# A change to a kernel

A Trainium2 kernel in Tile for eight cores. Each change is traced through the code before it is run; then its result is given, and at the end why.

## The inputs

From the reference program:

~~~python
D_MODEL = 1024
BATCH = 1
SEQ = 128
DEPTH = 1
DEC_BATCH = 1
DEC_SEQ = 1024
PAST_LEN = 256
GRID_W = 64
W_A = 256
W_B = 256
W_C = 512
HEAD_C = 64
H_C = W_C // HEAD_C
D_MIX = W_A + W_B + W_C
CONV_A = 3
CONV_B = 31
LORA_W = 64
LORA_A = 64
N_DIR = 2
OFF_B = 4 * W_A
OFF_C = OFF_B + 3 * W_B
SHIFT_W = 3 * W_C + N_DIR * LORA_W + N_DIR * LORA_A
OFF_G = OFF_C + SHIFT_W
D_IN = OFF_G + W_C
RMS_EPS = 1e-6
LN_EPS = 1e-5
GN_EPS = 64e-5
kernel_name = "hybrid_conv_rwkv7_flow_step"
_drawn_inputs = setup_float32
def setup_float32(seed: int = 0) -> dict:
    key = jax.random.key(0)
    ks = jax.random.split(key, 32)
    nrm = lambda i, shape, s: jax.random.normal(ks[i], shape, jnp.float32) * s
    L = DEPTH
    return {
        'x_prompt': nrm(0, (BATCH, SEQ, D_MODEL), 1.0),
        'x_sample': nrm(1, (DEC_BATCH, DEC_SEQ, D_MODEL), 1.0),
        'c': nrm(2, (DEC_BATCH, D_MODEL), 1.0),
        'state_rwkv': nrm(3, (DEC_BATCH, DEPTH, N_DIR, H_C, HEAD_C, HEAD_C), 0.3),
        'c_ctx': nrm(4, (D_MODEL,), 1.0),
        'ada_w': nrm(5, (L, D_MODEL, 3 * D_MODEL), 0.5 * D_MODEL ** -0.5),
        'ada_b': nrm(6, (L, 3 * D_MODEL), 0.02),
        'g_pre': 1.0 + nrm(7, (L, D_MODEL), 0.05),
        'g_post': 1.0 + nrm(8, (L, D_MODEL), 0.05),
        'w_in': nrm(9, (L, D_MODEL, D_IN), D_MODEL ** -0.5),
        'conv_a': nrm(10, (L, CONV_A, W_A), CONV_A ** -0.5),
        'conv_b': nrm(11, (L, CONV_B, W_B), CONV_B ** -0.5),
        'conv_b_bias': nrm(12, (L, W_B), 0.02),
        'ln_b_g': 1.0 + nrm(13, (L, W_B), 0.05),
        'ln_b_b': nrm(14, (L, W_B), 0.02),
        'mu': jax.random.uniform(ks[15], (L, SHIFT_W), jnp.float32, 0.1, 0.9),
        'w0': jax.random.uniform(ks[16], (L, N_DIR, W_C), jnp.float32, -4.0, 1.0),
        'w2': nrm(17, (L, N_DIR, LORA_W, W_C), 0.1 * LORA_W ** -0.5),
        'a0': nrm(18, (L, N_DIR, W_C), 0.5),
        'a2': nrm(19, (L, N_DIR, LORA_A, W_C), 0.1 * LORA_A ** -0.5),
        'k_k': 0.85 + nrm(20, (L, W_C), 0.05),
        'k_a': 1.0 + nrm(21, (L, W_C), 0.05),
        'r_k': nrm(22, (L, H_C, HEAD_C), 0.1),
        'gn_g': 1.0 + nrm(23, (L, W_C), 0.05),
        'gn_b': nrm(24, (L, W_C), 0.02),
        'w_out': nrm(25, (L, D_MIX, D_MODEL), D_MIX ** -0.5),
    }
def setup_float32(seed=0):
    import zlib
    import numpy as np
    out = dict(_drawn_inputs(seed))
    spreads = {}
    factors = {'state_rwkv': 7.734,
     'g_post': 3.986,
     'conv_b_bias': 8.0,
     'ln_b_g': 8.0,
     'ln_b_b': 49.869,
     'w2': 4.072,
     'gn_g': 5.306,
     'gn_b': 24.182}
    for name, (base, spread) in spreads.items():
        noise = np.random.default_rng([zlib.crc32(name.encode()), seed]).standard_normal(out[name].shape)
        drawn = base * np.exp(spread * noise) if base else spread * noise
        out[name] = __import__('jax').numpy.asarray(drawn.astype(out[name].dtype))
    for name, factor in factors.items():
        out[name] = (out[name] * factor).astype(out[name].dtype)
    return out
def setup_inputs():
    return {k: jnp.asarray(v).astype(jnp.bfloat16) for k, v in setup_float32(0).items()}
~~~

## The kernel

This version passes the check below. Parts that the changes do not touch are left out, as marked.

~~~python
import contextlib
from concourse import mybir
import concourse.bass as bass
from concourse.libnrt import PhysicalAddress
from concourse.replica_groups import get_dma_mask_from_physical, logical_to_physical_core_id
BF = mybir.dt.bfloat16
F32 = mybir.dt.float32
ALU = mybir.AluOpType
ACTF = mybir.ActivationFunctionType
AX = mybir.AxisListType
ALL = ("core_a", "core_b", "hbm")
GROUPS = [list(range(8))]
NT = 9
TOK = NT * 128
# ... lines 15 to 37 left out
C_L, C_R, C_K, C_V, C_G, C_A, C_B = 0, 32, 96, 160, 224, 288, 416
B_RK, B_LO, B_VG, B_XA, B_U1, NB = 0, 1, 2, 3, 7, 10
P_KK, P_KA, P_RK, P_A0, P_MRK, P_MV, P_ML, P_CBB, P_LG, P_LB, P_CA, P_CB, P_GPOST, NP = (
    0, 1, 2, 3, 4, 5, 6, 0, 1, 2, 3, 6, 35, 43)
W_LT, W_QB, W_BN, W_MT, W_QK, W_L, W_KN, NW = 0, 64, 128, 192, 256, 320, 384, 448
def kernel(tc, ins, outs):
# ... lines 44 to 50 left out
    ):
# ... lines 52 to 60 left out
        def ps2(shape, dt=F32):
            return psp2.tile(shape, dt, tag="b2", name="psb2")
        def ps1(shape, dt=F32):
            return psp1.tile(shape, dt, tag="b1", name="psb1")
        def tmp(shape, name, dt=BF):
            return wk.tile(shape, dt, tag="tmp", name=name, bufs=11)
        V, S, G, T = nc.vector, nc.scalar, nc.gpsimd, nc.tensor
        scope("loads")
        p16, p32, p64 = pid * 16, pid * 32, pid * 64
        man = tc.manual_schedule()
# ... lines 71 to 82 left out
        W = wk.tile([128, 8, 512], BF, tag="w0", name="W")
# ... lines 84 to 103 left out
        prow2 = cst.tile([NP, 128], BF, name="prow2")
        V.memset(prow[:], 0.0)
        V.memset(prow2[:], 0.0)
        def pload(row, src, shape3, n=1, pr=prow):
# ... lines 108 to 120 left out
        w0r = cst.tile([1, 128], BF, name="w0r")
        W2 = cst.tile([128, 128], BF, name="W2")
        A2 = cst.tile([128, 128], BF, name="A2")
        scope("constants")
        ident = cst.tile([128, 128], BF, name="ident")
        G.memset(ident[:], 1.0)
        G.affine_select(out=ident[:], in_=ident[:], compare_op=ALU.is_equal, fill=0.0, base=0,
                        pattern=[[-1, 128]], channel_multiplier=1)
        ada = cst.tile([128, 8, 6], F32, name="ada")
        LL = wk.tile([128, 2, 4, 290], BF, name="LL")
# ... lines 131 to 133 left out
        blk = tc.collective(replica_groups=GROUPS, shared_outs=[ada[:], hT[0][:], hT[1][:], LL[:], sta[:]], sems=5)
# ... lines 135 to 141 left out
        ones = cst.tile([128, 128], BF, name="ones")
# ... lines 143 to 149 left out
        G4 = cst.tile([128, 4], BF, name="G4")
# ... lines 151 to 199 left out
        def keep_warm(n):
            p = ps2([128, 2, 512])
            for i in range(n):
                T.matmul(p[:, 0, :], lhsT=ident[:], rhs=xr[:, 0:512], start=True, stop=True)
        pts = [ps1([128, 4, 144], BF) for i in range(2)]
        for i in range(2):
            for k in range(4):
                T.transpose(pts[i][:, k, 0:128], xn[:, 512 * i + 128 * k:512 * i + 128 * k + 128], ident[:])
            for k in range(4):
                T.transpose(pts[i][:, k, 128:144], xnp[:, 512 * i + 128 * k:512 * i + 128 * k + 128], ident[0:16, 0:16])
            if i == 0:
                V.tensor_copy(hl[0][:], pts[0][:])
            else:
                S.copy(hl[1][:], pts[1][:])
        scope("ada")
        adp = ps2([128, 3, 2])
        for n in range(3):
# ... lines 217 to 219 left out
            T.matmul(adp[:, n, :], lhsT=adb[:, 128 * n:128 * n + 128], rhs=ones[0:1, 0:2], start=False, stop=True)
# ... lines 221 to 229 left out
        col.wait_inc(col.sems[2], inc, acquire=[ada[:]])
        for i in range(2):
            col.wait_inc(col.sems[i], incs[i], acquire=[hT[i][:]])
        adv = ada[:].rearrange("p r (n m) -> p (r n) m", m=2)
        def hx(k, lo, hi, a, b):
            return hT[k // 4][:, lo:hi, k % 4, a:b]
# ... lines 236 to 241 stand in the diff
        for g in range(4):
            V.tensor_scalar(I4[32 * g:32 * g + 32, :], ident[32 * g:32 * g + 32, 32 * g:32 * g + 32], 0.5, None, op0=ALU.mult)
        nc.sync.dma_start(out=w0r[:].rearrange("o (a b) -> o a b", a=2), in_=ins["w0"][0:1])
        for d in range(2):
            nc.sync.dma_start(out=W2[64 * d:64 * d + 64, 64 * d:64 * d + 64], in_=ins["w2"][0, d])
            nc.sync.dma_start(out=A2[64 * d:64 * d + 64, 64 * d:64 * d + 64], in_=ins["a2"][0, d])
        wload(C_V, 2816, 1, 512, p64, 64)
        wload(C_G, 3584, 1, 512, p64, 64)
        wload(C_A, 0, 4, 256, p32, 32)
        wload(C_B, 1024, 3, 256, p32, 32)
        pload(P_CBB, rep(ins["conv_b_bias"][0:1, :], 4), (4, 32), 1, prow2)
        pload(P_LG, rep(ins["ln_b_g"][0:1, :], 4), (4, 32), 1, prow2)
        pload(P_LB, rep(ins["ln_b_b"][0:1, :], 4), (4, 32), 1, prow2)
        pload(P_CA, rep(ins["conv_a"][0], 4), (4, 32), 3, prow2)
        for j in range(4):
            n = 29 if j < 3 else 28
            nc.sync.dma_start(out=prow2[P_CB:P_CB + n, 32 * j:32 * j + 32], in_=ins["conv_b"][0, j:j + n, :])
        nc.sync.dma_start(out=prow2[P_GPOST:P_GPOST + 8, :], in_=ins["g_post"][0, :].rearrange("(k p) -> k p", p=128))
        gng = cst.tile([128, 64], BF, name="gng")
        gnb = cst.tile([128, 64], BF, name="gnb")
        nc.sync.dma_start(out=gng[:], in_=ins["gn_g"][0:1, :].broadcast_to([128, 64]))
        nc.sync.dma_start(out=gnb[:], in_=ins["gn_b"][0:1, :].broadcast_to([128, 64]))
        sti = cst.tile([64, 2, 64], BF, name="sti")
        nc.sync.dma_start(out=sti[:], in_=ins["state_rwkv"][0, 0, :, 0].rearrange("d v k -> v d k"))
        PADW = 1156
        SEG = ((128, 1024, 131), (0, 128, 1))
        zh = tmp([128, PADW], "zh")
        z1 = tmp([128, TOK], "z1")
        zv = tmp([128, PADW], "zv")
        og = [None, wk.tile([128, 8, 512], BF, name="og1")]
# ... lines 272 to 277 left out
        for z in (zh, zv):
            G.memset(z[:, 0:1], 0.0)
            G.memset(z[:, 129:131], 0.0)
            G.memset(z[:, 1155:1156], 0.0)
        for z in (zero[:], Sh[:, 0, :], ci[128][:], ci[32][:], uip[:], ogp[:], stg[:], og[1][:]):
            G.memset(z, 0.0)
        scope("params")
        gpt = ps2([128, 8], BF)
# ... lines 286 to 315 stand in the diff
                if m:
                    V.tensor_scalar(z, z, gs[:, k, 1:2], None, op0=ALU.mult)
                else:
                    S.activation(z, z, ACTF.Copy, scale=gs[:, k, 0:1])
        scope("lora")
        lo_ps = ps1([128, 2, 144])
        pm = ps2([128, 2, 512])
        pp_ = ps1([128, 128])
        def lora(k):
            for g in range(4):
                T.matmul(lo_ps[32 * g:32 * g + 32], lhsT=W[:, k, C_L:C_L + 32],
                         rhs=hx(k, 2 * g, 2 * g + 2, 0, 144), start=(k == 0), stop=(k == 7), tile_position=(0, 32 * g))
        def gemm2(dst, dstp, co, k):
            for h in range(2):
                T.matmul(dst[:, h, :], lhsT=W[:, k, co:co + 128], rhs=hx(k, 4 * h, 4 * h + 4, 0, 128), start=(k == 0), stop=(k == 7))
            T.matmul(dstp, lhsT=W[:, k, co:co + 128], rhs=hx(k, 0, 8, 128, 144), start=(k == 0), stop=(k == 7))
        for k in range(4):
            scale_rows(k)
        V.tensor_copy(shf[:], adv[:, 0:8, :])
# ... lines 335 to 341 stand in the diff
            lora(k)
            gemm2(pm, pp_[:], C_R, k)
        V.tensor_copy(par[:], prt[:])
        for g in range(1, 4):
            V.tensor_copy(par[32 * g:32 * g + 32, P_ML:P_ML + 1], par[0:32, P_ML:P_ML + 1])
        der = cst.tile([128, 12], F32, name="der")
# ... lines 348 to 360 stand in the diff
        for k in range(4, 6):
            gemm2(pm, pp_[:], C_R, k)
        bz1 = cst.tile([128, 2, 2], F32, name="bz1")
        V.tensor_scalar(bz1[:, 0, :], bz[:, B_RK, :], der[:, 0:1], None, op0=ALU.mult)
        V.tensor_scalar(bz1[:, 1, :], bz[:, B_RK, :], der[:, 3:4], None, op0=ALU.mult)
        hp = ps2([128, 4])
        for j, (sh, a, b) in enumerate(((0, 256, 290), (1, 1, 259))):
            for i, c_ in enumerate((a, b)):
# ... lines 369 to 371 left out
        for k in range(6, 8):
            gemm2(pm, pp_[:], C_R, k)
        zm = cst.tile([128, 290], BF, name="zm")
        los = cst.tile([128, 290], BF, name="los")
        V.tensor_scalar(los[:], zl[:, 1:291], der[:, 2:3], None, op0=ALU.mult)
        V.tensor_tensor(zm[:], zl[:, 0:290], zl[:, 2:292], op=ALU.add)
        V.scalar_tensor_tensor(los[:], zm[:], der[:, 5:6], los[:], op0=ALU.mult, op1=ALU.add)
        inc = 0
        for g in range(4):
            inc += col.remote_dma_broadcast_einops(LL[:, :, g, :], los[32 * g:32 * g + 32, :], remote_sem=col.sems[3],
# ... lines 382 to 408 stand in the diff
        V.tensor_tensor(sq[:], kr[0:64, :], kr[0:64, :], op=ALU.mult)
        V.tensor_scalar(der[:, 6:7], par[:, P_KA:P_KA + 1], 0.5, None, op0=ALU.mult)
        V.tensor_scalar(der[:, 7:8], par[:, P_KA:P_KA + 1], -0.5, 1.0, op0=ALU.mult, op1=ALU.add)
        V.tensor_scalar(der[:, 8:9], par[:, P_A0:P_A0 + 1], 0.5, None, op0=ALU.mult)
        scope("decay")
# ... lines 414 to 454 stand in the diff
        zap = wk.tile([32, 4, 128], BF, name="zap")
        pma = {}
        def gemm_a(q):
            if q % 2 == 0:
                pma[q // 2] = ps2([128, 2, 512])
            pv = pma[q // 2][:, q % 2, 0:288].rearrange("p (s j) -> p s j", s=2)
            for k in range(8):
                for g in range(4):
                    T.matmul(pv[32 * g:32 * g + 32], lhsT=W[:, k, C_A + 32 * q:C_A + 32 * q + 32],
                             rhs=hx(k, 2 * g, 2 * g + 2, 0, 144), start=(k == 0), stop=(k == 7), tile_position=(0, 32 * g))
        def evac_a(q):
            s2 = lambda z: z.rearrange("p (s j) -> p s j", s=2)
            pv = pma[q // 2][:, q % 2, 0:288].rearrange("p (s j) -> p s j", s=2)
            S.activation(s2(za[:, q, :]), pv[:, :, 0:128], ACTF.Identity, bias=bz[:, B_XA + q, 1:2])
            S.activation(s2(zpa[:, q, :]), pv[:, :, 128:144], ACTF.Identity, bias=bz[:, B_XA + q, 0:1])
        E = wk.tile([128, NT, 2, 128], BF, name="E")
        E3 = tmp([128, NT, 128], "E3")
        kd = wk.tile([128, TOK], BF, name="kd")
# ... lines 473 to 485 stand in the diff
                for d in range(2):
                    T.matmul(p[64 * d:64 * d + 64, t - t0], lhsT=lgw[:, t, 64 * d:64 * d + 64], rhs=tri[:, d], start=True, stop=True)
            S.activation(E[:, t0:t1], p[:], ACTF.Exp)
            S.activation(E3[:, t0:t1, :], p[:, :, 1, :], ACTF.Exp, scale=-1.0)
# ... lines 490 to 514 stand in the diff
        KdT = wk.tile([128, TOK], BF, name="KdT")
        KKT = tmp([128, TOK], "KKT")
        V.tensor_tensor(bb[:], bb[:], kk[:], op=ALU.mult)
        def scaled(t0, t1):
            v3 = lambda z: z[:].rearrange("p (t j) -> p t j", t=NT)[:, t0:t1]
            c3 = lambda z: z.rearrange("p t (c j) -> p t c j", c=2)
            kr4 = KRT[:].rearrange("p (t c) s j -> p t c s j", t=NT)[:, t0:t1]
            V.tensor_tensor(v3(KKT), v3(kk), E[:, t0:t1, 0, :], op=ALU.mult)
# ... lines 523 to 530 stand in the diff
        gm = wk.tile([128, NT, 2, NW], BF, tag="gm", name="gm")
        X = wk.tile([128, NT, 2, 128], BF, name="X")
        CC = [(t, c) for t in range(3) for c in range(2)]
        U6 = [(j, d, c) for j in range(3) for d in range(2) for c in range(2)]
        bch = lambda m, d: m[:, d, :].unsqueeze(1).broadcast_to([128, 3, m.shape[2]])
        dj = lambda z: z.rearrange("p t d w -> p d t w")
        def turn(tg):
            t0, t1 = TGS[tg]
            p = ps2([128, 3, 3, 128], BF)
            for t in range(t0, t1):
                for j, z in enumerate((KKT, BT, KdT)):
                    T.transpose(p[:, j, t - t0, :], z[:, 128 * t:128 * t + 128], ident[:])
            f = lambda j: p[:, j].rearrange("p t (d c) -> p t d c", d=2)
            S.copy(X[:, t0:t1, :, 0:64], f(0))
            S.activation(gm[:, t0:t1, :, W_BN:W_BN + 64], f(1), ACTF.Copy, scale=-1.0)
            S.copy(gm[:, t0:t1, :, W_KN:W_KN + 64], f(2))
        def gram(tg, which):
            t0, t1 = TGS[tg]
            p = ps2([128, 2, 512])
            if which == 0:
                pl_ = ps2([128, 2, 512])
                pl = pl_[:, :, 0:192].rearrange("p d (t w) -> p d t w", t=3)
            for d in range(2):
                dr = slice(64 * d, 64 * d + 64)
                for (j, c) in CC:
                    g = 2 * (t0 + j) + c
                    q = slice(64 * c, 64 * c + 64)
                    T.matmul(p[q, d, 128 * j:128 * j + 128], lhsT=(BT, KdT)[which][dr, 64 * g:64 * g + 64], rhs=KRT[dr, g],
                             start=True, stop=True, tile_position=(64 * d, 64 * c))
            if which == 0:
                for d in range(2):
                    dr = slice(64 * d, 64 * d + 64)
# ... lines 563 to 574 left out
        def mv(tg):
            t0, t1 = TGS[tg]
            p = ps1([128, 2, 3, 64])
            for (j, d, c) in U6:
                q = slice(64 * c, 64 * c + 64)
                T.matmul(p[q, d, j, :], lhsT=gm[q, t0 + j, d, W_MT:W_MT + 64], rhs=VC[q, t0 + j, :], start=True, stop=True,
                         tile_position=(64 * c, 64 * c))
# ... lines 582 to 584 left out
        for tg, (t0, t1) in enumerate(TGS):
            PZ[tg] = gm[:, t0:t1, :, W_LT:W_LT + 64]
            PT[tg] = gm[:, t0:t1, :, W_L:W_L + 64]
        def mm6(dst, lhs, rhs):
            for (j, d, c) in U6:
                q = slice(64 * c, 64 * c + 64)
                T.matmul(dst[q, d, j, :], lhsT=lhs[q, j, d, :], rhs=rhs[q, j, d, :], start=True, stop=True,
                         tile_position=(64 * c, 64 * c))
        def neu(st, tg, E_=S.copy):
            t0, t1 = TGS[tg]
            pa = ps2([128, 2, 512])
            npt = pz = None
            if st < 5:
                pz = rot.tile([128, 3, 2, 128], BF, tag="pz", name="pz", bufs=7)
                npt = rot.tile([128, 3, 2, 64], BF, tag="npt", name="npt", bufs=7)
            h3 = lambda a, n, w: a[:, 0:n].rearrange("p (d t w) -> p d t w", d=2, w=w)
            if st == 0:
                V.tensor_tensor(pz[:, :, :, 64:128], PZ[tg], I2.unsqueeze(1).unsqueeze(1).broadcast_to([128, 3, 2, 64]), op=ALU.add)
                pp, pt = h3(pa[:, 0], 384, 64), h3(pa[:, 1], 384, 64)
                mm6(pp, PT[tg], PZ[tg])
                mm6(pt, PZ[tg], PT[tg])
                S.copy(dj(pz[:, :, :, 0:64]), pp)
                E_(dj(npt[:]), pt)
            elif st < 4:
                pv = pa[:, :, 0:384].rearrange("p d (t w) -> p d t w", t=3)
                mm6(pv, PT[tg], PZ[tg])
                pb = ps1([128, 2, 3, 64])
                mm6(pb, PZ[tg][:, :, :, 0:64], PT[tg])
                S.copy(dj(pz[:, :, :, 0:64]), pv[:, :, :, 0:64])
                E_(dj(npt[:]), pb[:])
                V.tensor_tensor(dj(pz[:, :, :, 64:128]), pv[:, :, :, 64:128], dj(PZ[tg][:, :, :, 64:128]), op=ALU.add)
            else:
                pp, pt = h3(pa[:, 0], 384, 64), h3(pa[:, 1], 384, 64)
                mm6(pp, PT[tg], PZ[tg][:, :, :, 64:128])
                if st == 4:
                    mm6(pt, PZ[tg][:, :, :, 0:64], PT[tg])
                    E_(dj(npt[:]), pt)
                    V.tensor_tensor(dj(pz[:, :, :, 64:128]), pp, dj(PZ[tg][:, :, :, 64:128]), op=ALU.add)
# ... lines 623 to 636 stand in the diff
            G.tensor_tensor(c0[:, :, 1:w + 1], r3(cg), r3(xa), op=ALU.mult)
            co = wk.tile([n, rows, w], BF, name=f"co{n}")
            c2 = wk.tile([n, rows, w], BF, name=f"cp{n}")
            G.tensor_scalar(co[:], c0[:, :, 0:w], par2[0:n, P_CA:P_CA + 1], None, op0=ALU.mult)
            for i in range(1, 3):
                G.tensor_scalar(c2[:], c0[:, :, i:w + i], par2[0:n, P_CA + i:P_CA + i + 1], None, op0=ALU.mult)
                G.tensor_tensor(co[:], co[:], c2[:], op=ALU.add)
            tg_ = wk.tile([n, rows * w], BF, name=f"tg{n}")
            S.activation(tg_[:], ga, ACTF.Tanh, scale=0.5)
# ... lines 646 to 648 left out
            G.tensor_tensor(tg_[:], tg_[:], co[:].rearrange("p r w -> p (r w)"), op=ALU.mult)
            return tg_
        def finish_a():
            for g in range(4):
                S.copy(zap[:, :, 32 * g:32 * g + 32], zpa[32 * g:32 * g + 32, :, :])
# ... lines 654 to 659 left out
        def gemm_b(q):
            pmb[q] = p = ps1([128, 320])
            pv = p[:].rearrange("p (b j) -> p b j", b=4)
            for k in range(8):
                for g in range(4):
                    e = 80 if g & 1 else 64
                    T.matmul(pv[32 * g:32 * g + 32, :, 0:e], lhsT=W[:, k, C_B + 32 * q:C_B + 32 * q + 32],
                             rhs=hT[k // 4][:, g // 2::2, k % 4, 64 * (g & 1):64 * (g & 1) + e],
                             start=(k == 0), stop=(k == 7), tile_position=(0, 32 * g))
            S.activation(ub[:, q, :].rearrange("p (b j) -> p b j", b=4), pv[:, :, 0:64], ACTF.Identity, bias=bz[:, B_U1 + q, 1:2])
            for e in range(2):
                pr = slice(32 + 64 * e, 64 + 64 * e)
                S.activation(zbp[:, q, :].rearrange("p (s j) -> p s j", s=8)[:, e::2, :], pv[pr, :, 64:80], ACTF.Identity,
                             bias=bz[pr, B_U1 + q, 0:1])
# ... lines 674 to 687 left out
        def conv_b():
            cv = ps1([128, 256])
            for d in (0, 1, -1, 2, -2, 3, -3):
                lo, hi = max(0, -d), 4 - max(0, d)
# ... lines 692 to 715 left out
        def ln_b0():
            V.tensor_reduce(lst[:].rearrange("p a b -> p (a b)"), sta[:].rearrange("p r f -> p f r"), axis=AX.X, op=ALU.add)
            V.tensor_scalar(lst[:], lst[:], 1.0 / 256, None, op0=ALU.mult)
            V.tensor_tensor(lv[:], lst[:, 0, :], lst[:, 0, :], op=ALU.mult)
            V.tensor_tensor(lv[:], lst[:, 1, :], lv[:], op=ALU.subtract)
            V.tensor_scalar(lv[:], lv[:], 0.0, None, op0=ALU.max)
            rsq(lr[:], lv[:], 1e-5, 1.0, 9)
        def ln_b1():
            V.tensor_copy(lrm[:, 0, :], lr[:])
            V.tensor_tensor(lrm[:, 1, :], lr[:], lst[:, 0, :], op=ALU.mult)
            G.tensor_copy(lrx[:], lrm[:].unsqueeze(3).broadcast_to([128, 2, 9, 32]))
        tgb = [wk.tile([n, w], BF, name=f"tgb{n}") for (n, w) in ((128, 256), (32, 128))]
        ggc = cst.tile([128, 2, 8], BF, name="ggc")
        def gate_b2():
            for z, gb in zip(tgb, (ub[:, 2, :], zbp[:, 2, :])):
                S.activation(z[:], gb, ACTF.Tanh, scale=0.5)
                G.tensor_scalar(z[:], z[:], 0.25, 0.25, op0=ALU.mult, op1=ALU.add)
                G.tensor_tensor(z[:], z[:], gb, op=ALU.mult)
            G.tensor_tensor(ggc[:].rearrange("p m k -> p k m"), adv[:, 16:24, :],
                            par2[:, P_GPOST:P_GPOST + 8].unsqueeze(2).broadcast_to([128, 8, 2]), op=ALU.mult)
        bsc = cst.tile([128, NT], F32, name="bsc")
        sg = wk.tile([128, NT, 64], BF, name="sg")
        gsg = wk.tile([128, NT, 64], BF, name="gsg")
        bv = tmp([128, NT, 64], "bv", F32)
        def bonus():
            p = ps1([128, 16])
            for t in range(NT):
                T.matmul(p[:, t:t + 1], lhsT=bon[:, 128 * t:128 * t + 128], rhs=rkb[:], start=True, stop=True)
            S.copy(bsc[:], p[:, 0:NT])
            S.activation(sg[:], VN[:, :, 64:128], ACTF.Tanh, scale=0.5)
        def silu_g():
            G.tensor_scalar(sg[:], sg[:], 0.5, 0.5, op0=ALU.mult, op1=ALU.add)
            G.tensor_tensor(sg[:], sg[:], VN[:, :, 64:128], op=ALU.mult)
            G.tensor_tensor(gsg[:], sg[:], gng[:].unsqueeze(1).broadcast_to([128, NT, 64]), op=ALU.mult)
        def bonus_v():
            G.tensor_tensor(bv[:], VN[:, :, 0:64], bsc[:].unsqueeze(2).broadcast_to([128, NT, 64]), op=ALU.mult)
            G.tensor_tensor(bv[:], bv[:], gnb[:].unsqueeze(1).broadcast_to([128, NT, 64]), op=ALU.add)
# ... lines 753 to 762 stand in the diff
        DVG = cst.tile([128, 2, 128], BF, name="DVG")
        G.tensor_copy(vcs[0:64, 0:1], der[0:64, 1:2])
        G.tensor_copy(vcs[0:64, 1:2], der[0:64, 4:5])
        for j in range(2):
            G.tensor_scalar(DVG[:, j, :], ident[:], vcs[:, j:j + 1], None, op0=ALU.mult)
        CEN = cst.tile([64, 64], BF, name="CEN")
        G.tensor_scalar(CEN[:], ident[0:64, 0:64], -1.0 / 64, None, op0=ALU.add)
# ... lines 770 to 774 left out
        VN = wk.tile([128, NT, 128], BF, name="VN")
        pv1 = ps2([128, 8, 128])
        pv0 = ps1([128, 128])
        for t in range(NT):
            po = 1 if t == 0 else 131 + 128 * (t - 1)
            o = pv0[:] if t == 0 else pv1[:, t - 1, :]
            T.matmul(o, lhsT=zv[:, po:po + 128], rhs=DVG[:, 0, :], start=True, stop=False)
            T.matmul(o, lhsT=zv[:, po - 1:po + 127], rhs=DVG[:, 1, :], start=False, stop=False)
            T.matmul(o, lhsT=zv[:, po + 1:po + 129], rhs=DVG[:, 1, :], start=False, stop=True)
        VC = wk.tile([128, NT, 64], BF, name="VC")
        pvc = ps1([128, 8, 64])
        for t in range(1, NT):
            po = 131 + 128 * (t - 1)
            for i, (dl, j) in enumerate(((0, 0), (-1, 1), (1, 1))):
                T.matmul(pvc[:, t - 1, :], lhsT=zv[0:64, po + dl:po + dl + 128], rhs=DVC[:, j, :], start=(i == 0), stop=(i == 2))
        S.copy(VN[:, 0, :], pv0[:])
        S.copy(VN[:, 1:9, :], pv1[:])
# ... lines 792 to 799 stand in the diff
        for tg in range(3):
            neu(1, tg, V.tensor_copy if tg == 2 else S.copy)
        scope("conv_b")
        conv_b()
        stats_b()
        blk.__exit__(None, None, None)
        scope("turn")
        for tg in range(3):
            gram(tg, 1)
            turn(tg)
            mv(tg)
        scope("neumann")
# ... lines 812 to 819 stand in the diff
        for (wo, q0, nq, base) in ((wo0, 0, 2, 0), (wo0, 2, 2, 256), (wo1, 0, 4, 512)):
            src = ins["w_out"][0, base:base + 128 * nq, :].rearrange("(r q p) n -> r p q n", r=8, q=nq)
# ... lines 822 to 827 stand in the diff
            pv = p[:, :, 0:384].rearrange("p d (t w) -> p d t w", t=3)
# ... lines 829 to 834 stand in the diff
        for (t0, t1) in ((0, 1), (1, 9)):
            p = ps2([128, 2, 8, 64])
            for t in range(t0, t1):
                for c in range(2):
                    for d in range(2):
                        q = slice(64 * c, 64 * c + 64)
                        dr = slice(64 * d, 64 * d + 64)
                        o = p[dr, c, 0 if t == 0 else (t - 1 if d == 0 else 8 - t), :]
                        T.matmul(o, lhsT=gm[q, t, d, W_KN:W_KN + 64], rhs=VC[q, t, :], start=True, stop=False, tile_position=(64 * c, 64 * d))
                        T.matmul(o, lhsT=gm[q, t, d, W_BN:W_BN + 64], rhs=WU[q, t, d, 64:128], start=False, stop=True, tile_position=(64 * c, 64 * d))
            hv = H[:, 2 * t0:2 * t1, :].rearrange("p (i c) k -> p c i k", c=2)
            pv = PC[:, 2 * t0:2 * t1].rearrange("p (i c) -> p c i", c=2)
            n = t1 - t0
            for c in range(2):
                V.tensor_tensor(hv[0:64, c], p[0:64, c, 0:n], pv[0:64, c].unsqueeze(2).broadcast_to([64, n, 64]), op=ALU.mult)
                V.tensor_tensor(hv[64:128, 1 - c], p[64:128, c, 0:n], pv[64:128, 1 - c].unsqueeze(2).broadcast_to([64, n, 64]), op=ALU.mult)
# ... lines 851 to 853 left out
        for (t0, t1) in TGS:
            p = ps2([128, 2, 512])
            pv = p[:, :, 0:384].rearrange("p c (t w) -> p c t w", t=3)
            for c in range(2):
                T.matmul(pv[:, c], lhsT=ident[:], rhs=ZI[:].unsqueeze(1).broadcast_to([128, 3, 128]), start=True, stop=False,
                         skip_group_check=True)
            for (j, d, c) in U6:
                t = t0 + j
                q = slice(64 * c, 64 * c + 64)
                dr = slice(64 * d, 64 * d + 64)
# ... lines 864 to 878 stand in the diff
        p = ps1([128, 64])
        T.matmul(p[:], lhsT=sti[:].rearrange("v d k -> v (d k)"), rhs=CEN[:], start=True, stop=True)
        V.tensor_copy(Sh[:, 2, :], p[:])
        def slot(g):
            return 1 - g if g < 2 else 19 - g
        def local(t, y):
            for d in range(2):
                for c in range(2):
                    q = slice(64 * c, 64 * c + 64)
                    T.matmul(y[q, :], lhsT=gm[q, t, d, W_QK:W_QK + 64], rhs=VC[q, t, :], start=False, stop=False,
                             tile_position=(64 * c, 64 * c), skip_group_check=True)
                    T.matmul(y[q, :], lhsT=gm[q, t, d, W_QB:W_QB + 64], rhs=WU[q, t, d, 64:128], start=False, stop=False,
                             tile_position=(64 * c, 64 * c), skip_group_check=True)
        def read(s):
            for d in range(2):
                g = s if d == 0 else slot(s)
                c = g & 1
                dr = slice(64 * d, 64 * d + 64)
                o = ybank(g // 2)[c ^ d][64 * c:64 * c + 64, :]
                for m in (RhT[dr, g, :], KRT[dr, g, 1, :]):
                    T.matmul(o, lhsT=m, rhs=Sh[dr, s, :], start=False, stop=False,
                             tile_position=(64 * d, 64 * c), skip_group_check=True)
        banks.close()
        bk = banks.enter_context(tc.psum_pool(name="psc", bufs=1))
        def bank(i, shape, dt=F32):
            return bk.tile(shape, dt, tag=f"k{i}", name=f"bank{i}")
        def advance(s, dst):
            p = pscan[:, 64 * (s & 7):64 * (s & 7) + 64]
            for d in range(2):
                g = s if d == 0 else slot(s)
                dr = slice(64 * d, 64 * d + 64)
                T.matmul(p[dr, :], lhsT=GT[dr, g, :], rhs=Sh[dr, s, :], start=True, stop=True, tile_position=(64 * d, 64 * d))
            V.scalar_tensor_tensor(dst, p, PC[:, s:s + 1], H[:, s, :], op0=ALU.mult, op1=ALU.add)
        man = tc.manual_schedule()
# ... lines 913 to 931 left out
        class GN:
# ... lines 933 to 942 left out
            def copy(self):
                S.copy(self.y, self.banks_()[0])
# ... lines 945 to 977 left out
        blk = tc.collective(replica_groups=GROUPS, shared_outs=[YrA[:], YrC[:], YrP[:], stg[:], og[0][:], og[1][:], ogp[:]], sems=8)
# ... lines 979 to 1089 left out
        pp_ = [bank(4 + h, [128, 512]) for h in range(2)]
# ... lines 1091 to 1113 left out
        def to_first(sends):
            for arm in tc.SwitchCoreId([mybir.EngineType.Pool], n=256):
# ... lines 1116 to 1120 left out
                for (o, s_, whole, sem) in sends:
                    col.remote_dma(o(r), s_, remote_sem=col.sems[sem], local_sem=None, pid=dst.pnc, routing_id=dst.rid,
                                   dma_engine_mask=mask(r))
                if r == 0:
                    for (o, s_, whole, sem) in sends:
# ... lines 1126 to 1144 left out
~~~

## The check

Each version is built for the chip and then run in the instruction-level simulator with its race detector on. The run must end, and the outputs must be finite and agree with the reference within bounds. A version can fail by a data race, a semaphore race, a deadlock, NaN or inf, wrong values, a read of memory that it has not written, or a refusal by the build. The simulator fills memory that was never written with NaN and refuses most reads of bytes that still belong to an earlier tile. Tile gives a tile its slot at its first write; tiles of one tag take their slots in the order in which the code first writes them, while other ready work may be reordered; a deadlock over slots is found when the kernel is built. The race detector takes semaphore waits and drains, with what follows from them, as order. Queue order serves between TensorE's matmuls and transposes, except in the row-tile case below; on another engine it does not order a compute instruction's write after an earlier compute instruction's read, whatever the distance. It also counts as data races, when nothing orders them, two engines on one PSUM bank and 32-partition quadrant, reads included; two matmuls from different row tiles of one tiling mode into one bank and quadrant; and two Pool instructions in which different Q7 cores both read or both write the same 16 partitions, the cores being counted from each operand's start partition. A wait on an engine's compute instruction covers its earlier compute instructions. Most reads of SBUF or PSUM bytes last written under another tensor's name are refused, padding included.

## Change 1, to the kernel above

~~~diff
--- before.py
+++ after.py
@@ -236,6 +236,11 @@
         V.tensor_copy(W[0:1, 0, C_V:C_V + 1], hl[1][0:1, 0, 0:1])
         masks(0)
         masks(1)
+        REP = cst.tile([128, 4, 32], BF, name="REP")
+        for g in range(4):
+            q = slice(32 * g, 32 * g + 32)
+            V.tensor_copy(REP[q], ident[q, q].unsqueeze(1).broadcast_to([32, 4, 32]))
+        REP = REP[:].rearrange("p a b -> p (a b)")
         V.tensor_copy(SHF[:, 0, 32:128], ident[:, 0:96])
         V.tensor_copy(SHF[:, 1, 0:96], ident[:, 32:128])
         I4 = cst.tile([128, 32], BF, name="I4")
@@ -286,30 +291,19 @@
         T.transpose(gpt[:], gpre[:], ident[0:8, 0:8])
         gp = cst.tile([128, 8], F32, name="gp")
         V.tensor_copy(gp[:], gpt[:])
-        keep_warm(5)
+        keep_warm(9)
         gs = cst.tile([128, 8, 2], F32, name="gs")
         V.scalar_tensor_tensor(gs[:], adv[:, 8:16, :], 1.0, gp[:].unsqueeze(2).broadcast_to([128, 8, 2]),
                                op0=ALU.add, op1=ALU.mult)
         shf = cst.tile([128, 8, 2], BF, name="shf")
         par = cst.tile([128, 7], F32, name="par")
         bz = cst.tile([128, NB, 2], F32, name="bz")
-        br = cst.tile([2, 512], BF, name="br")
-        def bias(lo, hi, s0, s1, specs):
+        bv_ = cst.tile([128, 4, 2], BF, name="bv_")
+        def bias(co, n):
             p = ps2([128, 2, 512])
-            brp, bzp = p[0:2, 0, :], p[:, 1, 0:2 * NB].rearrange("p (a b) -> p a b", b=2)
-            V.memset(bzp, 0.0)
             for k in range(8):
-                T.matmul(brp[:, lo:hi], lhsT=shf[:, k, :], rhs=W[:, k, lo:hi], start=(k == 0), stop=(k == 7))
-            def first():
-                V.tensor_copy(br[:, lo:hi], brp[:, lo:hi])
-            def second():
-                for slot, co, n, r in specs:
-                    for g in range(r):
-                        T.matmul(bzp[32 * g:32 * g + n, slot, :], lhsT=br[:, co:co + n], rhs=ident[0:2, 0:2],
-                                 start=True, stop=True, tile_position=(0, 32 * g))
-            def third():
-                V.tensor_copy(bz[:, s0:s1, :], bzp[:, s0:s1, :])
-            return first, second, third
+                T.matmul(p[0:n, 0, 0:2], lhsT=W[:, k, co:co + n], rhs=shf[:, k, :], start=(k == 0), stop=(k == 7))
+            return p
         def scale_rows(k):
             for m, (a, b) in enumerate(((128, 144), (0, 128))):
                 z = hx(k, 0, 8, a, b)
@@ -335,7 +329,9 @@
         for k in range(2):
             lora(k)
             gemm2(pm, pp_[:], C_R, k)
-        b1_, b2_, b3_ = bias(0, C_V, 0, 2, [(B_LO, C_L, 32, 4), (B_RK, C_R, 128, 1)])
+        pb1 = bias(C_R, 128)
+        for k in range(8):
+            T.matmul(pb1[0:32, 0, 2:4], lhsT=W[:, k, C_L:C_L + 32], rhs=shf[:, k, :], start=(k == 0), stop=(k == 7))
         prt = ps2([128, 7], BF)
         T.transpose(prt[:], prow[:], ident[0:7, 0:7])
         for k in range(2, 4):
@@ -348,13 +344,14 @@
         V.tensor_scalar(der[:, 0:3], par[:, P_MRK:P_MRK + 3], -1.0, 1.0, op0=ALU.mult, op1=ALU.add)
         V.tensor_scalar(der[:, 3:6], par[:, P_MRK:P_MRK + 3], 0.5, None, op0=ALU.mult)
         scale_rows(4)
-        b1_()
-        b2_()
+        V.tensor_copy(bz[:, B_RK, :], pb1[:, 0, 0:2])
+        V.tensor_copy(bv_[0:32, 0, :], pb1[0:32, 0, 2:4])
+        T.matmul(pb1[:, 1, 0:2], lhsT=REP[0:32, :], rhs=bv_[0:32, 0, :], start=True, stop=True)
         for k in range(4, 8):
             if k > 4:
                 scale_rows(k)
             lora(k)
-        b3_()
+        V.tensor_copy(bz[:, B_LO, :], pb1[:, 1, 0:2])
         zl = cst.tile([128, 292], BF, name="zl")
         S.activation(zl[:, 1:257].rearrange("p (a b) -> p a b", a=2), lo_ps[:, :, 0:128], ACTF.Identity, bias=bz[:, B_LO, 1:2])
         S.activation(zl[:, 259:291].rearrange("p (a b) -> p a b", a=2), lo_ps[:, :, 128:144], ACTF.Identity, bias=bz[:, B_LO, 0:1])
@@ -382,27 +379,23 @@
                                                    repeat="R (a p) f -> S (R p) a f", sizes={"a": 2})
         col.wait_inc(col.sems[3], inc, acquire=[LL[:]])
         scope("rkvg")
-        b1_, b2_, b3_ = bias(C_V, 512, 2, NB, [(B_VG, C_V, 128, 1)] + [(B_XA + q, C_A + 32 * q, 32, 4) for q in range(4)]
-                             + [(B_U1 + q, C_B + 32 * q, 32, 4) for q in range(3)])
+        pb1 = bias(C_V, 128)
         flat = lambda z: z[:].rearrange("p a b -> p (a b)")
         S.activation(z1[:, 128:TOK], flat(pm), ACTF.Identity, scale=der[:, 0:1], bias=bz1[:, 0, 1:2])
         V.tensor_scalar(zh[:, 1:129], pp_[:], der[:, 3:4], bz1[:, 1, 0:1], op0=ALU.mult, op1=ALU.add)
         S.activation(zh[:, 131:1155], flat(pm), ACTF.Identity, scale=der[:, 3:4], bias=bz1[:, 1, 1:2])
         S.activation(z1[:, 0:128], pp_[:], ACTF.Identity, scale=der[:, 0:1], bias=bz1[:, 0, 0:1])
-        b1_()
         pm = ps2([128, 2, 512])
         pp_ = ps1([128, 128])
-        for k in range(7):
+        for k in range(5):
             gemm2(pm, pp_[:], C_V, k)
-            if k == 3:
-                b2_()
         R2 = wk.tile([128, TOK], BF, name="R2")
         K2 = wk.tile([128, TOK], BF, name="K2")
         for (o, ln, po) in SEG:
             V.tensor_tensor(z1[:, o:o + ln], z1[:, o:o + ln], zh[:, po - 1:po - 1 + ln], op=ALU.add)
             V.tensor_tensor(K2[64:128, o:o + ln], z1[64:128, o:o + ln], zh[64:128, po + 1:po + 1 + ln], op=ALU.add)
         V.tensor_copy(K2[0:64, :], K2[64:128, :])
-        b3_()
+        V.tensor_copy(bz[:, B_VG, :], pb1[:, 0, 0:2])
         kr = tmp([128, TOK], "kr")
         V.tensor_scalar(kr[:], K2[:], par[:, P_KK:P_KK + 1], None, op0=ALU.mult)
         sq = tmp([64, TOK], "sq")
@@ -414,41 +407,50 @@
         tl = tmp([128, NT, 128], "tl")
         S.activation(tl[:, 1:9, :].rearrange("p (g t) f -> p g (t f)", g=4), LL[:, 0, :, 0:256], ACTF.Tanh)
         S.activation(tl[:, 0, :].rearrange("p (g f) -> p g f", g=4), LL[:, 0, :, 258:290], ACTF.Tanh)
-        pw = [ps1([128, 1, 128]), ps2([128, 8, 128])]
-        for p in pw[::-1]:
-            for t in range(0, p.shape[1], 4):
-                w = min(4, p.shape[1])
-                T.matmul(p[:, t:t + w, :], lhsT=ones[0:1, :], rhs=w0r[:].unsqueeze(1).broadcast_to([1, w, 128]), start=True, stop=False,
-                         skip_group_check=True)
+        misc = ps1([128, 512])
+        pw0, pa0, kps = misc[:, 0:128], misc[:, 128:256], misc[:, 256:256 + NT]
+        pa1 = ps2([128, 2, 512])
+        pw1 = ps2([128, 8, 128])
+        for z, w in ((pw1[:, 0:4], 4), (pw1[:, 4:8], 4), (pw0.unsqueeze(1), 1)):
+            T.matmul(z, lhsT=ones[0:1, :], rhs=w0r[:].unsqueeze(1).broadcast_to([1, w, 128]), start=True, stop=False,
+                     skip_group_check=True)
+        for h in range(2):
+            T.matmul(pa1[:, h, :], lhsT=A2[:], rhs=LL[:, 1, 2 * h:2 * h + 2, 0:256], start=True, stop=True)
+        T.matmul(pa0, lhsT=A2[:], rhs=LL[:, 1, :, 258:290], start=True, stop=True)
         for t in list(range(1, NT)) + [0]:
-            T.matmul(pw[t > 0][:, max(t - 1, 0), :], lhsT=tl[:, t, :], rhs=W2[:], start=False, stop=True, skip_group_check=True)
-        gemm2(pm, pp_[:], C_V, 7)
+            T.matmul(pw1[:, t - 1, :] if t else pw0, lhsT=tl[:, t, :], rhs=W2[:], start=False, stop=True, skip_group_check=True)
+        for k in range(5, 8):
+            gemm2(pm, pp_[:], C_V, k)
+        for t in range(NT):
+            T.matmul(kps[:, t:t + 1], lhsT=sq[:, 128 * t:128 * t + 128], rhs=ones[0:64, 0:1], start=True, stop=True)
+        ta = tmp([128, TOK], "ta")
         tw = wk.tile([128, NT, 128], F32, tag="e", name="tw")
-        S.activation(tw[:, 1:9], pw[1][:], ACTF.Tanh, scale=0.5)
-        S.activation(tw[:, 0:1], pw[0][:], ACTF.Tanh, scale=0.5)
+        S.activation(ta[:, 128:TOK], flat(pa1), ACTF.Tanh, scale=0.5, bias=der[:, 8:9])
+        S.activation(tw[:, 1:9], pw1[:], ACTF.Tanh, scale=0.5)
+        S.activation(ta[:, 0:128], pa0, ACTF.Tanh, scale=0.5, bias=der[:, 8:9])
+        S.activation(tw[:, 0, :], pw0, ACTF.Tanh, scale=0.5)
+        for i, (a_, b_) in enumerate(((131, 643), (643, 1155))):
+            S.activation(zv[:, a_:b_], pm[:, i, :], ACTF.Identity, bias=bz[:, B_VG, 1:2])
         S.activation(zv[:, 1:129], pp_[:], ACTF.Identity, bias=bz[:, B_VG, 0:1])
         for (o, ln, po) in SEG:
             V.tensor_tensor(R2[0:64, o:o + ln], z1[0:64, o:o + ln], zh[0:64, po + 1:po + 1 + ln], op=ALU.add)
-        kps = ps1([128, 16])
-        for t in range(NT):
-            T.matmul(kps[:, t:t + 1], lhsT=sq[:, 128 * t:128 * t + 128], rhs=ones[0:64, 0:1], start=True, stop=True)
         kss = cst.tile([128, NT], F32, name="kss")
-        V.tensor_copy(kss[:], kps[:, 0:NT])
+        V.tensor_copy(kss[:], kps)
         kri = cst.tile([128, NT], F32, name="kri")
         rsq(kri[:], kss[:], 1e-12, 1.0, NT)
         krb = cst.tile([128, NT], BF, name="krb")
         G.tensor_copy(krb[:], kri[:])
-        ta = tmp([128, TOK], "ta")
-        pa0 = ps1([128, 128])
-        pa1 = ps2([128, 2, 512])
-        for h in range(2):
-            T.matmul(pa1[:, h, :], lhsT=A2[:], rhs=LL[:, 1, 2 * h:2 * h + 2, 0:256], start=True, stop=True)
-        T.matmul(pa0[:], lhsT=A2[:], rhs=LL[:, 1, :, 258:290], start=True, stop=True)
         lgw = tmp([128, NT, 128], "lgw")
-        V.tensor_scalar(lgw[:], tw[:], -0.5 * 0.6065306597126334, -0.5 * 0.6065306597126334, op0=ALU.mult, op1=ALU.add)
-        V.tensor_scalar(zv[:, 131:1155], flat(pm), bz[:, B_VG, 1:2], None, op0=ALU.add)
-        S.activation(ta[:, 128:TOK], flat(pa1), ACTF.Tanh, scale=0.5, bias=der[:, 8:9])
-        S.activation(ta[:, 0:128], pa0[:], ACTF.Tanh, scale=0.5, bias=der[:, 8:9])
+        for s_ in (slice(1, 9), slice(0, 1)):
+            V.tensor_scalar(lgw[:, s_], tw[:, s_], -0.5 * 0.6065306597126334, -0.5 * 0.6065306597126334, op0=ALU.mult, op1=ALU.add)
+        par2 = cst.tile([128, NP], F32, name="par2")
+        Dm = wk.tile([128, 29, 32], BF, name="Dm")
+        def par_late():
+            prt = ps1([128, NP], BF)
+            T.transpose(prt[:], prow2[:], ident[0:NP, 0:NP])
+            V.tensor_copy(par2[:], prt[:])
+            G.tensor_tensor(Dm[:], I4[:].unsqueeze(1).broadcast_to([128, 29, 32]),
+                            par2[:, P_CB:P_CB + 29].unsqueeze(2).broadcast_to([128, 29, 32]), op=ALU.mult)
         Ys = wk.tile([128, 8, 144], BF, name="Ys")
         za = wk.tile([128, 4, 256], BF, name="za")
         zpa = wk.tile([128, 4, 32], BF, name="zpa")
@@ -473,13 +475,7 @@
         bb = tmp([128, TOK], "bb")
         kk = wk.tile([128, TOK], BF, name="kk")
         TGS = ((0, 3), (3, 6), (6, 9))
-        pks = []
-        def pk(tg):
-            t0, t1 = TGS[tg]
-            p = ps1([128, 3, 128])
-            for t in range(t0, t1):
-                T.matmul(p[:, t - t0, :], lhsT=krb[:, t:t + 1].broadcast_to([128, 128]), rhs=ident[:], start=True, stop=True)
-            V.tensor_tensor(kk[:, 128 * t0:128 * t1], kr[:, 128 * t0:128 * t1], p[:].rearrange("p a b -> p (a b)"), op=ALU.mult)
+        pk1 = ps2([128, 8, 128])
         def decay(t0, t1):
             p = (ps1 if t0 == 0 else ps2)([128, t1 - t0, 2, 128])
             for t in range(t0, t1):
@@ -490,25 +486,28 @@
         decay(1, 5)
         decay(5, 9)
         decay(0, 1)
+        par_late()
         V.tensor_scalar(kd[:], ta[:], der[:, 6:7], der[:, 7:8], op0=ALU.mult, op1=ALU.add)
         V.tensor_tensor(kd[:], kd[:], K2[:], op=ALU.mult)
         V.tensor_scalar(bb[:], ta[:], 0.5, 0.5, op0=ALU.mult, op1=ALU.add)
-        for tg in range(3):
-            pk(tg)
-        gemm_a(0)
+        pk0 = ps1([128, 128])
+        for t in list(range(1, NT)) + [0]:
+            T.matmul(pk1[:, t - 1, :] if t else pk0[:], lhsT=krb[:, t:t + 1].broadcast_to([128, 128]), rhs=ident[:], start=True, stop=True)
+        V.tensor_tensor(kk[:, 128:TOK], kr[:, 128:TOK], pk1[:].rearrange("p a b -> p (a b)"), op=ALU.mult)
+        V.tensor_tensor(kk[:, 0:128], kr[:, 0:128], pk0[:], op=ALU.mult)
         pcp = ps1([128, NCH])
         for t in range(NT):
             T.matmul(pcp[0:64, 2 * t:2 * t + 2], lhsT=lgw[:, t, 0:64], rhs=IND[:, 0, :], start=True, stop=True)
             sl = 0 if t == 0 else 18 - 2 * t
             T.matmul(pcp[64:128, sl:sl + 2], lhsT=lgw[:, t, 64:128], rhs=IND[:, 1, :], start=True, stop=True)
         PC = cst.tile([128, NCH], F32, name="PC")
+        S.copy(R2[64:128, :], R2[0:64, :])
         S.activation(PC[:], pcp[:], ACTF.Exp)
-        S.copy(R2[64:128, :], R2[0:64, :])
+        pb1 = bias(C_A, 128)
+        for k in range(8):
+            T.matmul(pb1[0:96, 0, 2:4], lhsT=W[:, k, C_B:C_B + 96], rhs=shf[:, k, :], start=(k == 0), stop=(k == 7))
+        gemm_a(0)
         gemm_a(1)
-        evac_a(0)
-        evac_a(1)
-        gemm_a(2)
-        gemm_a(3)
         scope("scaled")
         KRT = wk.tile([128, NCH, 2, 64], BF, name="KRT")
         BT = wk.tile([128, TOK], BF, name="BT")
@@ -523,8 +522,19 @@
             V.tensor_tensor(v3(BT), v3(bb), E3[:, t0:t1], op=ALU.mult)
             V.tensor_copy(kr4[:, :, :, 0, :], c3(v3(KKT)))
             V.tensor_tensor(kr4[:, :, :, 1, :], c3(v3(R2)), c3(E[:, t0:t1, 1, :]), op=ALU.mult)
+        V.tensor_copy(bv_[:, 2, :], pb1[:, 0, 0:2])
+        V.tensor_copy(bv_[0:96, 3, :], pb1[0:96, 0, 2:4])
+        for q in range(7):
+            j = q % 4
+            T.matmul(pb1[:, 1, 2 * q:2 * q + 2], lhsT=REP[32 * j:32 * j + 32, :], rhs=bv_[32 * j:32 * j + 32, 2 + q // 4, :],
+                     start=True, stop=True, tile_position=(32 * j, 0))
         scaled(0, 5)
+        V.tensor_copy(bz[:, B_XA:NB, :], pb1[:, 1, 0:14].rearrange("p (a b) -> p a b", b=2))
         scaled(5, 9)
+        evac_a(0)
+        evac_a(1)
+        gemm_a(2)
+        gemm_a(3)
         bon = wk.tile([128, TOK], BF, name="bon")
         G.tensor_tensor(bon[:], R2[:], kd[:], op=ALU.mult)
         scope("grams")
@@ -623,14 +633,6 @@
                 else:
                     V.tensor_tensor(dj(Z5[:, t0:t1]), pp, dj(PZ[tg][:, :, :, 64:128]), op=ALU.add)
             PZ[tg], PT[tg] = pz, npt
-        par2 = cst.tile([128, NP], F32, name="par2")
-        Dm = wk.tile([128, 29, 32], BF, name="Dm")
-        def par_late():
-            prt = ps1([128, NP], BF)
-            T.transpose(prt[:], prow2[:], ident[0:NP, 0:NP])
-            V.tensor_copy(par2[:], prt[:])
-            G.tensor_tensor(Dm[:], I4[:].unsqueeze(1).broadcast_to([128, 29, 32]),
-                            par2[:, P_CB:P_CB + 29].unsqueeze(2).broadcast_to([128, 29, 32]), op=ALU.mult)
         def branch_a(n, rows, w, xa, bg, cg, ga):
             c0 = ci[n]
             r3 = lambda a: a.rearrange("p (r w) -> p r w", w=w)
@@ -753,10 +755,10 @@
             G.tensor_tensor(bv[:], bv[:], sg[:], op=ALU.mult)
         evac_a(2)
         evac_a(3)
-        par_late()
         man.__exit__(None, None, None)
         for tg in range(3):
             gram(tg, 0)
+            neu(0, tg, V.tensor_copy)
         V.tensor_tensor(KdT[:].rearrange("p (t j) -> p t j", t=NT), kd[:].rearrange("p (t j) -> p t j", t=NT), E3[:], op=ALU.mult)
         finish_a()
         scope("vn")
@@ -792,8 +794,6 @@
         S.copy(VC[:, 1:9, :], pvc[:])
         G.tensor_copy(VC[:, 0, :], VN[:, 0, 0:64])
         scope("neumann")
-        for tg in range(3):
-            neu(0, tg, V.tensor_copy)
         gemm_b(1)
         gemm_b(0)
         gate_b()
@@ -812,8 +812,7 @@
         for st in range(2, 6):
             for tg in range(3):
                 neu(st, tg, V.tensor_copy if tg == 2 and st < 4 else S.copy)
-        gemm_b(2)
-        gate_b2()
+        ln_b0()
         scope("gate")
         wo0 = wk.tile([128, 4, 1024], BF, tag="hT0", name="wo0")
         wo1 = wk.tile([128, 4, 1024], BF, tag="hT1", name="wo1")
@@ -822,6 +821,8 @@
             for r in range(8):
                 nc.sync.dma_start(out=wo[16 * r:16 * r + 16, q0:q0 + nq, :], in_=src[r])
         scope("mvtx")
+        man = tc.manual_schedule()
+        man.__enter__()
         WU = wk.tile([128, NT, 2, 128], BF, name="WU")
         for (t0, t1) in TGS:
             p = ps2([128, 2, 512])
@@ -829,6 +830,7 @@
             mm6(pv, Z5[:, t0:t1], X[:, t0:t1])
             S.copy(WU[:, t0:t1, 0, :], pv[:, 0])
             V.tensor_copy(WU[:, t0:t1, 1, :], pv[:, 1])
+        ln_b1()
         scope("H")
         H = wk.tile([128, NCH, 64], BF, name="H")
         pcb = lambda z: z.unsqueeze(3).broadcast_to([64, z.shape[1], z.shape[2], 64])
@@ -864,15 +866,12 @@
                 T.matmul(pv[dr, c, j, :], lhsT=WU[q, t, d, 0:64], rhs=gm[q, t, d, W_QB:W_QB + 128], start=False, stop=True,
                          tile_position=(64 * c, 64 * d), skip_group_check=True)
             S.copy(GR[:, 2 * t0:2 * t1, :].rearrange("p (t c) k -> p c t k", c=2), pv)
+        gemm_b(2)
         bonus()
-        ln_b0()
+        gate_b2()
         silu_g()
-        ln_b1()
         bonus_v()
-        man = tc.manual_schedule()
-        man.__enter__()
-        og[0] = wk.tile([128, 8, 512], BF, tag="w0", name="og0")
-        G.memset(og[0][:], 0.0)
+        og[0] = W
         man.__exit__(None, None, None)
         scope("scan")
         Sf = cst.tile([128, 64], BF, name="Sf")
~~~

### Trace

1. Hunks in order.
- REP: new [128,4,32] BF constant, four VectorE copies from `ident`, one per quadrant.
- `keep_warm` 5→9, `bias` rewritten: it writes `p[0:n, 0, 0:2]` of a two-bank tile; `br` and the memset go, `bv_` comes.
- First use: `pb1` holds C_R in columns 0:2, C_L in 2:4, and a REP product in bank 1.
- rkvg: `pb1 = bias(C_V, 128)`; five C_V steps instead of seven before the lora part.
- decay: `misc` [128,512] F32 holds `pw0`, `pa0` and `kps`; `pa1` and `pw1` are b2 tiles; `par_late` moves up.
- `pk1` and `pk0` replace three tiles; `pb1 = bias(C_A, 128)` follows.
- scaled: seven REP matmuls into `pb1[:, 1, ...]` with `tile_position=(32 * j, 0)`.
- `neu(0)`, `gemm_b(2)`, `gate_b2`, `ln_b0`, `ln_b1` move; a manual section starts earlier; `og[0] = W` without a memset.

2. REP: does each quadrant hold the replicated identity? For g=2, `REP[64:96]` takes `ident[64:96, 64:96]` four times. Input and output start in the same quadrant. `REP[0:32,:].T @ bv_[0:32,0,:]` gives output partition 32a+b the value `bv_[b]`, which is the fourfold replication the old `r = 4` loop gave. The arithmetic holds.

3. First `pb1`. Bank 0, columns 0:2 finish with `stop=(k == 7)` before columns 2:4 start. The second group's `start` clears bits, not data, and no later matmul accumulates on columns 0:2. VectorE then reads both, and the product goes to bank 1 in a single matmul on rows 0:32. One row tile only, so no partner collides. `bv_[0:32, 0]` is written by the line before. Closed by those two copies.

4. b2 slots around rkvg. Live: the old `pm`, `pb1`, then the new `pm`. The earlier version already had `pm`, `p` of `bias` and `prt` open together, so three such tiles fit. `pw1` is written before `pa1`; `pb1` is released by `V.tensor_copy(bz[:, B_VG, :], pb1[:, 0, 0:2])`, which stands earlier and depends on z1 and zh, whose readings of the old `pm` also stand earlier. No wait points forward. The buffer counts themselves are in lines left out.

5. `misc` is 512 × 4 = 2048 bytes, one whole bank. Order on TensorE within the manual section:
- `z = pw0.unsqueeze(1)`: `start=True, stop=False`, columns 0:128 get w0, bits set.
- `T.matmul(pa0, lhsT=A2[:], ..., start=True, stop=True)`: columns 128:256, 128 partitions.
- t = 0, last in `list(range(1, NT)) + [0]`: `T.matmul(pw0, lhsT=tl[:, 0, :], rhs=W2[:], start=False, stop=True)`.

Does the middle one disturb the first group? On PSUM the Trainium skill says a first matmul clears the written-bits of the whole 2 KiB bank over every quadrant its output touches, whichever bytes it writes. So columns 0:128 lose their bits while keeping w0 as data. The t = 0 matmul finds clear bits and overwrites. Tile 0 (the prompt's 128 tokens) keeps only the lora product and loses w0. For t = 1 and t = 8, `pw1` has its own banks, two of them with one start each, columns 0:4 and 4:8; no other start falls there, so those sums stand. This is a finding: finite, wrong decay for the prompt, w0 drawn in [-4, 1].

6. `kps` later starts in the same bank, nine times. `pw0` and `pa0` are complete by then and need no bits. The activations that read them follow in code, and pairs of engines on one tensor's bank are ordered by Tile. No further harm.

7. The second REP use. `pb1` from C_A: bank 0, columns 0:2 and 2:4, copied into `bv_[:, 2]` and `bv_[0:96, 3]`. For q = 6, j = 2, slot 3, rows 64:96 are read: written. Then run the loop:
- q = 0: row tile (0,0), K = 32, output `pb1[:, 1, 0:2]`, partitions 0:128.
- q = 1: row tile (32,0), output `pb1[:, 1, 2:4]`, partitions 0:128.
- q = 3: row tile (96,0), columns 6:8.
- q = 4: row tile (0,0) again, columns 8:10; q = 6: row tile (64,0), columns 12:14.

All seven land in bank 1 and all four quadrants, from four row tiles of one tiling mode. Does anything order q = 0 and q = 1? Both take operands from REP and `bv_`, and need only the VectorE copies before them. Their outputs are disjoint columns. TensorE queue order does not serve across row tiles of one tiling mode; the Trainium skill says of PSUM that different row tiles may not access one bank at once, and that two such writes into one bank and quadrant raise a collision, or give silently wrong sums at 1–2 columns. Tile leaves two TensorE writes of one bank to queue order. No VectorE read stands between them; the only reader, `V.tensor_copy(bz[:, B_XA:NB, :], ...)`, comes after `scaled(0, 5)`. The pair is unordered.

8. Is that pattern present elsewhere harmlessly? `gram` writes `p[q, d, ...]` with row 64d, so the row tile selects the bank; `mm6` uses (64c, 64c), so the row tile selects the partitions; H uses row 64c into `p[dr, c]`, again a bank per row tile. The old `bias` used only row 0: `tile_position=(0, 32 * g)`. The new loop alone mixes row tiles in one bank.

9. Remaining places. `par_late` now follows the prow2 loads and I4, and is defined before its use. `neu(0, tg)` after `gram(tg, 0)` uses `gm` slices defined in `PZ` and `PT`; whether I2 precedes is not printed nearby. `og[0] = W`: same shape [128,8,512], the name of the bytes is kept, and columns 0:512 hold finite weights. Which parts are read unreceived is in the lines left out. `gemm_b(2)` still reads W before the collective opens with `og[0][:]` among its shared outputs.

10. Ranking. Two faults are certain. The lost w0 shows only when outputs are compared. The REP matmuls from row tiles 0, 32, 64 and 96 into bank 1 are met by the race detector while the kernel runs. The forecast is a data race, with wrong prompt values behind it.

Verdict before the run: it fails with a data race (chance of passing: 4 in 100).

### Result

The version failed with a data race.

~~~text
concourse.bass_interp.WorkerRaceCondition: Worker process crashed during simulation: 1 (exit code 1), 2 (exit code 1), 3 (exit code 1), 4 (exit code 1), 5 (exit code 1), 6 (exit code 1), 7 (exit code 1), 8 (exit code 1)
Worker 1 raised bass_rust.PsumBankConflict: PSUM bank conflict (core 0): PE WRITE(psb2_707) and the earlier PE WRITE(psb2_707) both use PSUM bank 5, partitions 0-31, and nothing orders them: the earlier instruction is PE instruction #628 and engine PE is only synchronized with PE instructions through #498. PSUM collision: two Tensor Engine matmuls from different row tiles (stationary operands at SBUF partitions 0 and 32, tiling mode 32x128) write the same PSUM bank quadrant (partitions 0-127 and 0-127) without ordering. The PE array runs different row tiles of one tiling mode concurrently; on  [cut]
Prior Instruction I-797 :  PE Matmult wait:S[DVE_88]>=115 out=[dt.float32@psb2_707_set+512:[[1024, 128], [1, 2]]] in=[dt.bfloat16@bv__389_set+4:[[8, 32], [1, 2]], dt.bfloat16@REP_303_set:[[128, 32], [1, 128]]] start_tensor_calc=True stop_tensor_calc=True tile_size=(32, 128) tile_position=(0, 0) ldweights=False  layer=timed_kernel/scaled
Current Instruction I-798 :  PE Matmult out=[dt.float32@psb2_707_set+514:[[1024, 128], [1, 2]]] in=[dt.bfloat16@bv__389_set+260:[[8, 32], [1, 2]], dt.bfloat16@REP_303_set+4096:[[128, 32], [1, 128]]] start_tensor_calc=True stop_tensor_calc=True tile_size=(32, 128) tile_position=(32, 0) ldweights=False  layer=timed_kernel/scaled
Prior Instruction Traceback:
File "kernel.py", line 529, in kernel
T.matmul(pb1[:, 1, 2 * q:2 * q + 2], lhsT=REP[32 * j:32 * j + 32, :], rhs=bv_[32 * j:32 * j + 32, 2 + q // 4, :],
Current Instruction Traceback:
File 
~~~

## Trying a fix

Step 7 found this fault: I-797 and I-798 are its q = 0 and q = 1, from row tiles (0, 0) and (32, 0), both writing psb2_707's second half, PSUM bank 5. Only one row tile may write there. Step 5's lost w0 is mended too, by starting pa0 first.

~~~diff
--- before.py
+++ after.py
@@ -299,5 +299,5 @@
         par = cst.tile([128, 7], F32, name="par")
         bz = cst.tile([128, NB, 2], F32, name="bz")
-        bv_ = cst.tile([128, 4, 2], BF, name="bv_")
+        bv_ = cst.tile([128, 8, 2], BF, name="bv_")
         def bias(co, n):
             p = ps2([128, 2, 512])
@@ -412,4 +412,5 @@
         pa1 = ps2([128, 2, 512])
         pw1 = ps2([128, 8, 128])
+        T.matmul(pa0, lhsT=A2[:], rhs=LL[:, 1, :, 258:290], start=True, stop=True)
         for z, w in ((pw1[:, 0:4], 4), (pw1[:, 4:8], 4), (pw0.unsqueeze(1), 1)):
             T.matmul(z, lhsT=ones[0:1, :], rhs=w0r[:].unsqueeze(1).broadcast_to([1, w, 128]), start=True, stop=False,
@@ -417,5 +418,4 @@
         for h in range(2):
             T.matmul(pa1[:, h, :], lhsT=A2[:], rhs=LL[:, 1, 2 * h:2 * h + 2, 0:256], start=True, stop=True)
-        T.matmul(pa0, lhsT=A2[:], rhs=LL[:, 1, :, 258:290], start=True, stop=True)
         for t in list(range(1, NT)) + [0]:
             T.matmul(pw1[:, t - 1, :] if t else pw0, lhsT=tl[:, t, :], rhs=W2[:], start=False, stop=True, skip_group_check=True)
@@ -523,10 +523,8 @@
             V.tensor_copy(kr4[:, :, :, 0, :], c3(v3(KKT)))
             V.tensor_tensor(kr4[:, :, :, 1, :], c3(v3(R2)), c3(E[:, t0:t1, 1, :]), op=ALU.mult)
-        V.tensor_copy(bv_[:, 2, :], pb1[:, 0, 0:2])
-        V.tensor_copy(bv_[0:96, 3, :], pb1[0:96, 0, 2:4])
         for q in range(7):
-            j = q % 4
-            T.matmul(pb1[:, 1, 2 * q:2 * q + 2], lhsT=REP[32 * j:32 * j + 32, :], rhs=bv_[32 * j:32 * j + 32, 2 + q // 4, :],
-                     start=True, stop=True, tile_position=(32 * j, 0))
+            j, h = q % 4, 2 * (q // 4)
+            V.tensor_copy(bv_[0:32, 1 + q, :], pb1[32 * j:32 * j + 32, 0, h:h + 2])
+        T.matmul(pb1[:, 1, 0:14], lhsT=REP[0:32, :], rhs=bv_[0:32, 1:8, :].rearrange("p a b -> p (a b)"), start=True, stop=True)
         scaled(0, 5)
         V.tensor_copy(bz[:, B_XA:NB, :], pb1[:, 1, 0:14].rearrange("p (a b) -> p a b", b=2))
~~~

Seven VectorE copies bring the bias blocks to partitions 0 to 31, and one matmul from row tile 0 fills columns 0:14, so no second row tile writes that bank. In misc, pa0 finishes before pw0 starts, and no start falls before t = 0 accumulates. Slot order is unchanged, and bv_ grows by only 16 bytes per partition. The main risk is a later fault that the race hid, such as W serving as og[0] without zeros. Chance of passing: 77 in 100.

The patched version passed the check.

The pass confirms that one matmul from row tile 0 ends the race, a cure that keeps REP and the per-block biases; nothing ran on a chip. Moving `pa0` was not tested alone. "Only one row tile may write there" is too wide: writes that are ordered may come from different row tiles. Seven VectorE copies replace two, and the w0 matmuls now queue behind `pa0`'s wait for `LL`. REP's copies for g = 1 to 3 are now unread.

## Why change 1 failed

The PSUM skill page gives the rule: different row tiles of one tiling mode may not write one bank and quadrant at the same time, and TensorE queue order does not separate them. Before the change, `bias` replicated with `tile_position=(0, 32 * g)`, always row 0, so queue order was enough.

A chip would be harmed: the skill page records silently wrong sums at 1-2 fp32 columns per matmul, and each of these writes two.

The trace in hindsight. Step 7 decided it. Step 5's fault in `misc` stands by the skill page's zero-region rule: the start of `pa0` clears the bits under `pw0`. The first run stopped before any comparison, so its effect on values was not run. The patched version does not have it, since `pa0` now precedes the w0 matmuls.

Step 8 is right about H: `p` is [128, 2, 8, 64] in F32, so c selects a 2048-byte bank. Its last sentence, "The new loop alone mixes row tiles in one bank", is too wide: `mm6` also puts row tiles 0 and 64 into one bank, but on different partitions. In the printed code the new loop alone mixes row tiles of one tiling mode in one bank and quadrant.

Steps 4 and 9 leaned on left-out lines. Step 4 also says that the copy into `bz[:, B_VG, :]` depends on z1 and zh; it reads only `pb1` and merely stands after their additions in VectorE's code.

To carry over. When matmuls with several row offsets in `tile_position` replace ones at row 0, check that row tiles of one tiling mode have their own PSUM banks or quadrants, or that something beyond TensorE queue order separates their writes. When PSUM tiles are merged into one bank, check that no start that touches an open group's quadrants falls between that group's matmuls.
